# Two hybrid mixer layers, an attention block and a routed expert block

A Trainium2 kernel in raw Bass, and a series of changes to it. Each change is traced through the code, then its result is given.

The kernel keeps 256 tokens of width 1024 in x and runs two mixer layers with an MLP, a second block with neighbourhood, dilated and memory attention, and 32 gated experts. The sync engine streams weight chunks through a ring of four slots, the tensor engine multiplies into eight PSUM banks, and the scalar and vector engines empty the banks and prepare the next operands. Most intermediate tiles are cut from one large buffer, region, whose bytes are reused under different names from phase to phase. Every order is written by hand: each bank has a full and a free semaphore, link makes an engine wait for its own last instruction, and named semaphores join the engines. The experts run in a hardware loop of 16 trips with two experts each, whose waits are computed from the loop index.

## The inputs

The reference program's inputs, by name, type and shape:

~~~text
x: float32 [1, 256, 1024]
norm_mix: float32 [2, 1024]
w_in: float32 [2, 1024, 6856]
qn_dsa: float32 [2, 64]
kn_dsa: float32 [2, 64]
hgrn_lb: float32 [2, 512]
hgrn_onorm: float32 [2, 64]
w_br_sb: float32 [2, 384, 1024]
w_br_dsa: float32 [2, 384, 1024]
w_br_hgrn: float32 [2, 256, 1024]
w_out: float32 [2, 1024, 1024]
norm_mlp: float32 [2, 1024]
w_up: float32 [2, 1024, 4096]
w_down: float32 [2, 4096, 1024]
mem_2: float32 [1, 256, 1024]
g_mix_2: float32 [1, 1024]
w_in_2: float32 [1, 1024, 4096]
qk_gain_2: float32 [1, 3, 2, 64]
na_rpb_2: float32 [1, 8, 15, 31]
t5_table_2: float32 [32, 12]
g_mem_2: float32 [1, 1024]
w_mem_kv_2: float32 [1, 1024, 512]
w_out_2: float32 [1, 1024, 1024]
g_ffn_2: float32 [1, 1024]
w_r1_2: float32 [1, 1024, 4]
b_r1_2: float32 [1, 4]
w_r2_2: float32 [1, 1024, 32]
b_r2_2: float32 [1, 32]
w1_2: float32 [1, 32, 1024, 512]
w3_2: float32 [1, 32, 1024, 512]
w2_2: float32 [1, 32, 512, 1024]
~~~

## The kernel

This version passes the check below. Parts that the changes do not touch are left out, as marked.

~~~python
import math
from contextlib import ExitStack
import numpy as np
import concourse.bass as bass
from concourse import mybir
F32 = mybir.dt.float32
U32 = mybir.dt.uint32
ALU = mybir.AluOpType
ACT = mybir.ActivationFunctionType
AX = mybir.AxisListType
P = 128
T = 256
NT = T // P
D = 1024
KD = D // P
DEPTH = 2
HD = 64
EPS = 1e-6
F_MIN = 1e-12
NEG = -1e30
N_SB, N_DSA, N_IDX, N_HG, HG_DV, HG_CHUNK = 6, 6, 8, 4, 64, 64
SPLITS = [("sq", 384), ("sk", 384), ("sv", 384), ("dq", 384), ("dk", 64), ("dv", 64), ("iq", 512),
          ("ik", 64), ("iw", 8), ("hq", 512), ("hf", 512), ("hi", 256), ("hg", 256),
          ("gsb", 1024), ("gdsa", 1024), ("ghg", 1024)]
COL = {}
# ... lines 26 to 29 left out
D_IN = _at
IDX_SCALE = float((64 * N_IDX) ** -0.5)
TOPK = 64
RH = 18
D_FF = 4 * D
NF = D_FF // P
NA_HEADS, DIL_HPG, DIL_G, MEM_HEADS = 8, 4, 3, 4
IN2 = 4096
GRID = 64
N_EXP, N_GRP, EPG = 32, 4, 8
D_EXP = 512
DIL = ((128, 1), (512, 4), (2048, 16))
SLOTS = 4
MSLOTS = 6
RING = 6
def chunks_of_layer(l):
    c = [("w_in", 0, 8, COL["sq"], 384), ("w_in", 0, 8, COL["sk"], 384), ("w_in", 0, 8, COL["sv"], 384),
         ("w_in", 0, 8, COL["dq"], 512), ("w_in", 0, 8, COL["iq"], 512), ("w_in", 0, 8, COL["ik"], 72),
         ("w_in", 0, 8, COL["hq"], 512), ("w_in", 0, 8, COL["hf"], 512), ("w_in", 0, 8, COL["hi"], 256),
         ("w_in", 0, 8, COL["hg"], 256)]
    c += [("w_in", 0, 8, COL["gsb"] + 512 * j, 512) for j in range(6)]
    c += [("w_br", 0, 8, 512 * j, 512) for j in range(2)]
    c += [("w_out", 0, 8, 512 * j, 512) for j in range(2)]
    c += [("w_up", 0, 8, 512 * j, 512) for j in range(8)]
    c += [("w_down", 1024 * kb, 8, 512 * n, 512) for kb in range(4) for n in range(2)]
    return [(l,) + x for x in c]
def chunks_of_block2():
    c = [("w_mem_kv_2", 0, 8, 0, 512)]
    c += [("w_in_2", 0, 8, 512 * j, 512) for j in range(8)]
    c += [("w_out_2", 0, 8, 512 * j, 512) for j in range(2)]
    return [(0,) + x for x in c]
# ... lines 61 to 95 left out
MIX = mixer_steps()
def attn_steps(n):
    s = []
    for u in range(n + 3):
        for kind, v in (("dl", u), ("dn", u - 1), ("dt", u - 2), ("dp", u - 3)):
            if 0 <= v < n:
                s.append((kind, v))
    return s
class Banks:
    def __init__(self, full, free):
        self.full_sem, self.free_sem = full, free
        self.uses = [0] * 8
        self.turn, self.long_turn = 0, 0
        self.at = {}
    def give(self, key, long=False):
        if long:
            b = RING + self.long_turn % 2
# ... lines 113 to 119 left out
    def bank(self, key):
        return self.at[key][0]
    def full(self, key):
        b, u = self.at[key]
        return self.full_sem[b], u + 1
    def freed(self, key):
        b, u = self.at[key]
        return self.free_sem[b], u + 1
    def before(self, key):
        b, u = self.at[key]
        return self.free_sem[b], u
def build(nc, a, out):
    ctx = ExitStack()
    with ctx:
        ctx.enter_context(nc.allow_non_contiguous_dma(reason="parameter columns of a few KiB"))
        def sb(name, shape, dt=F32):
            return ctx.enter_context(nc.sbuf_tensor(name, shape, dt))
        def sem(name):
            return ctx.enter_context(nc.semaphore(name))
        CW = a["c_main"].shape[1]
# ... lines 140 to 145 left out
        REGION = 27584
        region = sb("region", [P, REGION])
        class Cutter:
            def __init__(self, tile, end, at=0):
                self.tile, self.end, self.at = tile, end, at
            def cut(self, *dims):
                n = math.prod(dims)
                v = self.tile[:, self.at:self.at + n]
                self.at += n
                assert self.at <= self.end, self.at
                if len(dims) == 2:
                    v = v.rearrange("p (a b) -> p a b", a=dims[0])
                elif len(dims) == 3:
                    v = v.rearrange("p (a b c) -> p a b c", a=dims[0], b=dims[1])
                return v
# ... lines 161 to 190 left out
        A = Cutter(region, REGION)
        sqT, skT, sv = A.cut(3, T), A.cut(3, T), A.cut(NT, 384)
        E = [Cutter(region, REGION, 1024 * j).cut(N_HG, T) for j in range(2)]
        dv = A.cut(NT, HD)
        at_RT = A.at
        RT = A.cut(9, T)
        ymul = [Cutter(region, REGION, at_RT + 768 * j).cut(768) for j in range(2)]
        at_R = A.at
        R = A.cut(NT, RH, HD)
        mixT = Cutter(region, REGION, at_R).cut(KD, T)
        hqT = A.cut(N_HG, T)
        at_f = A.at
        fT = A.cut(N_HG, T)
        og, og2 = Cutter(region, REGION, at_f).cut(8, HD), Cutter(region, REGION, at_f + 512).cut(8, HD)
        kT, bT = A.cut(N_HG, T), A.cut(N_HG, T)
        attT, attX = A.cut(N_HG, NT, P), A.cut(N_HG, P)
        hv, hgs = A.cut(NT, T), A.cut(NT, T)
        sbL = [A.cut(384) for _ in range(2)]
        sbA = [A.cut(384) for _ in range(4)]
        at_rel = A.at
        rel = [A.cut(T) for _ in range(2)]
        score, negsel = A.cut(NT, T), A.cut(NT, T)
        osT, odT, ohT = A.cut(3, T), A.cut(3, T), A.cut(2, T)
        prb = [A.cut(T) for _ in range(4)]
        prT = [A.cut(NT, P) for _ in range(3)]
        hsg = [Cutter(region, REGION, at_f + 1024 + 256 * j).cut(T) for j in range(2)]
        gT = A.cut(24, T)
        xn = gT[:, 0:8, :].rearrange("p m t -> p (m t)").rearrange("p (i d) -> p i d", i=NT)
        ra = Cutter(region, REGION, at_rel).cut(896)
        sq14 = ra.rearrange("p (i h d) -> p i h d", i=NT, h=7)
        M = Cutter(region, REGION)
        hid = M.cut(NF, T)
        hrl = [M.cut(T) for _ in range(4)]
        C = Cutter(region, REGION)
        xn2, memT = C.cut(NT, D), C.cut(KD, T)
        PP, kv = C.cut(NT, IN2), C.cut(NT, 512)
        PT = C.cut(24, T)
        na_bias = C.cut(NA_HEADS, 6, GRID)
        dil_bias = C.cut(12, 384)
        xn2_flat = xn2.rearrange("p i d -> p (i d)")
        memT_flat = memT.rearrange("p k t -> p (k t)")
        PT_flat = PT.rearrange("p c t -> p (c t)")
        hT_flat = hT[:, :, :].rearrange("p k t -> p (k t)")
        prb2 = [hT_flat[:, 0:768], hT_flat[:, 768:1536], xn2_flat[:, 0:768], xn2_flat[:, 768:1536]]
        prT2 = [memT_flat[:, 0:768].rearrange("p (s t) -> p s t", s=6),
                memT_flat[:, 768:1536].rearrange("p (s t) -> p s t", s=6),
                PP[:, 0, 2304:3072].rearrange("p (s t) -> p s t", s=6)]
        zero_bias = memT_flat[:, 1536:1792]
        squares = xn2_flat[:, 0:1536]
        t5_onehot, t5_tab = PT_flat[0:32, 0:1536], PT_flat[0:32, 1536:1548]
        t5_mask, t5_rows = PT_flat[0:4, 2048:3584], PT_flat[0:4, 4096:5632]
        def oT2(c):
            return PP[:, c // 4, T * (c % 4):T * (c % 4) + T]
        X = Cutter(region, REGION)
        wslot = [ring[:, j, :, :] for j in range(SLOTS)] + [X.cut(KD, 512) for _ in range(MSLOTS - SLOTS)]
        aT = [X.cut(4, T) for _ in range(2)]
        gate = [X.cut(T) for _ in range(2)]
        sgm = [X.cut(T) for _ in range(2)]
        hm = [X.cut(T) for _ in range(4)]
        xn3 = X.cut(NT, D)
        rl = X.cut(NT, 36)
        grp = [X.cut(NT, N_GRP) for _ in range(6)]
        fine = [X.cut(NT, N_EXP) for _ in range(6)]
        one = [X.cut(NT, 1) for _ in range(12)]
        gateT = X.cut(T)
        zeros = X.cut(P)
        psum = [ctx.enter_context(nc.psum_tensor(f"bank{b}", [P, 512], F32)) for b in range(8)]
        NA_ROW = NA_HEADS * 15 * 31
        na_dram = nc.dram_tensor("na_bias_rows", [GRID, NA_ROW], F32, kind="Internal").ap()
        t5_dram = nc.dram_tensor("t5_bias_rows", [12, P, 512], F32, kind="Internal").ap()
        gate_dram = nc.dram_tensor("gate_rows", [N_EXP, T], F32, kind="Internal").ap()
        bank_full = [sem(f"bank{b}_full") for b in range(8)]
        bank_free = [sem(f"bank{b}_free") for b in range(8)]
        slot_full = [sem(f"slot{j}_full") for j in range(MSLOTS)]
        (down_chunk_used, consts_loaded, x_loaded, params_loaded, eps_set, act_step, dve_step, std_ready,
         rows_normed, log1p_ready, sp_ready, sba_ready, head_sums, head_std, R_ready, sig_ready, f_ready,
         logf_ready, level_exponents, level_exps, level_ready, o_sums, o_std, og_ready, rel_used, rowmax_ready,
         exps_ready, probs_ready, probsT_used, gates_ready, mix_ready, hid_ready, lb_shifted, lb_exps,
         mem_loaded, t5_loaded, t5_masked, t5_stored, bias_loaded, seg_squared, seg_sums, seg_std, seg_normed,
         router_shifted, router_exps, gates_made, gateT_ready, gate_stored, y_step, aT_ready, sig2_ready,
         out_ready, out_stored, na_stored, zeros_set) = [sem(n) for n in (
             "down_chunk_used consts_loaded x_loaded params_loaded eps_set act_step dve_step std_ready "
             "rows_normed log1p_ready sp_ready sba_ready head_sums head_std R_ready sig_ready f_ready "
             "logf_ready level_exponents level_exps level_ready o_sums o_std og_ready rel_used rowmax_ready "
             "exps_ready probs_ready probsT_used gates_ready mix_ready hid_ready lb_shifted lb_exps "
             "mem_loaded t5_loaded t5_masked t5_stored bias_loaded seg_squared seg_sums seg_std seg_normed "
             "router_shifted router_exps gates_made gateT_ready gate_stored y_step aT_ready sig2_ready "
             "out_ready out_stored na_stored zeros_set").split()]
        gate_row = [sem(f"gate_row{j}") for j in range(2)]
        chunks = chunks_of_layer(0) + chunks_of_layer(1) + chunks_of_block2()
        CL, NCH = len(chunks_of_layer(0)), len(chunks)
        arrive, slot_total = [], [0] * MSLOTS
        for n, c in enumerate(chunks):
            slot_total[n % SLOTS] += 16 * (3 if c[1] == "w_br" else 1)
            arrive.append((slot_full[n % SLOTS], slot_total[n % SLOTS]))
        def slot(n):
            return ring[:, n % SLOTS, :, :]
        bk = Banks(bank_full, bank_free)
        last_use = [None] * NCH
        for l in range(DEPTH):
# ... lines 291 to 299 left out
            for s in MIX:
                if s[0] in ("g", "rt", "z", "u", "o", "ix", "hl", "hx", "ho", "oht"):
                    bk.give((l,) + s)
                    if s[0] == "g" and s[1] % 4 == 3:
# ... lines 304 to 307 left out
                elif s[0] == "dp" and s[1] % 4 == 0:
                    bk.give((l, "pair", s[1] // 4), long=True)
            for m in range(KD):
                bk.give((l, "yab", m))
# ... lines 312 to 338 left out
            def __init__(self, tag, first, units, prb, prT, pair_out):
                self.tag, self.first, self.units = tag, first, units
                self.prb, self.prT, self.pair_out = prb, prT, pair_out
# ... lines 342 to 418 left out
        def _(sp):
            sp.dma_start(x[:, :, :], a["x"].rearrange("b (i p) d -> p (b i) d", p=P)).then_inc(x_loaded, 16)
            sp.dma_start(cst[:, :], a["c_main"]).then_inc(consts_loaded, 16)
            for n, (l, name, r0, kt, c0, w) in enumerate(chunks):
                if n >= SLOTS:
                    sp.wait_ge(*last_use[n - SLOTS])
                s = slot(n)
                if name == "w_br":
                    k = 0
                    for part, kk in (("w_br_sb", 3), ("w_br_dsa", 3), ("w_br_hgrn", 2)):
                        src = a[part][l, :, c0:c0 + w].rearrange("(k p) n -> p k n", p=P)
                        sp.dma_start(s[:, k:k + kk, 0:w], src).then_inc(arrive[n][0], 16)
                        k += kk
                else:
                    src = a[name][l, r0:r0 + kt * P, c0:c0 + w].rearrange("(k p) n -> p k n", p=P)
                    sp.dma_start(s[:, 0:kt, 0:w], src).then_inc(arrive[n][0], 16)
            for n in range(NCH - SLOTS, NCH):
                sp.wait_ge(*last_use[n])
            sp.wait_ge(gate_stored, 16)
            with sp.Fori(0, N_EXP // 2) as it:
                for e in range(2):
                    ex = it * 2 + e
                    sp.wait_ge(y_step, it * 2 + (e + 0))
                    sp.dma_start(gate[e], gate_dram[bass.ds(ex, 1), :].broadcast_to([P, T])
                                 ).then_inc(gate_row[e], 16)
                    for j, name in enumerate(("w1_2", "w3_2", "w2_2")):
                        q = 3 * e + j
                        src = a[name][0, bass.ds(ex, 1), :, :].rearrange("e (k p) n -> p (e k) n", p=P)
                        dst = wslot[q]
                        if j == 2:
                            dst = dst.rearrange("p k n -> p (k n)").rearrange("p (k n) -> p k n", k=4)
                        sp.dma_start(dst, src).then_inc(slot_full[q], 16)
        n_params = [0]
        @block.gpsimd
        def _(pool):
            def col(dst, src):
                pool.dma_start(dst, src.rearrange("(k p) -> p k", p=P)).then_inc(params_loaded, 16)
                n_params[0] += 16
            def row(dst, src, w):
                pool.dma_start(dst, src.unsqueeze(0).broadcast_to([P, w])).then_inc(params_loaded, 16)
                n_params[0] += 16
            for l in range(DEPTH):
                col(g_mix[:, l, :], a["norm_mix"][l])
                col(g_mlp[:, l, :], a["norm_mlp"][l])
                col(lbraw[:, l, :], a["hgrn_lb"][l])
                row(qn[:, l, :], a["qn_dsa"][l], HD)
                row(kn[:, l, :], a["kn_dsa"][l], HD)
                row(onorm[:, l, :], a["hgrn_onorm"][l], HD)
            col(g_mix2, a["g_mix_2"][0])
            col(g_mem2, a["g_mem_2"][0])
            col(g_ffn2, a["g_ffn_2"][0])
            for j in range(6):
                row(qkg[:, j, :], a["qk_gain_2"][0, j // 2, j % 2], HD)
            row(rbias[:, 0:N_GRP], a["b_r1_2"][0], N_GRP)
            row(rbias[:, N_GRP:36], a["b_r2_2"][0], N_EXP)
            for dst, name in ((wr[:, :, 0:N_GRP], "w_r1_2"), (wr[:, :, N_GRP:36], "w_r2_2")):
                pool.dma_start(dst, a[name][0].rearrange("(k p) n -> p k n", p=P)).then_inc(params_loaded, 16)
                n_params[0] += 16
            for w in down_done[DEPTH - 1]:
                pool.wait_ge(*w)
            pool.dma_start(xn2, a["mem_2"].rearrange("b (i p) d -> p (b i) d", p=P)).then_inc(mem_loaded, 16)
            pool.dma_start(t5_onehot, a["c_t5"]).then_inc(t5_loaded, 16)
            pool.dma_start(t5_mask, a["c_t5m"]).then_inc(t5_loaded, 16)
            pool.dma_start(t5_tab, a["t5_table_2"]).then_inc(t5_loaded, 16)
            rows, cols = 15, 31
            pool.dma_start(na_dram, a["na_rpb_2"].rearrange("l h r c -> l (h r c)").broadcast_to([GRID, NA_ROW])
                           ).then_inc(na_stored, 16)
            pool.wait_ge(na_stored, 16)
            for r in range(2):
                for h in range(NA_HEADS):
                    src = bass.AP(tensor=na_dram.tensor, offset=(h * rows + 5 - r) * cols + 15,
                                  ap=[[NA_ROW - 1, GRID], [cols, 6], [1, GRID]])
                    pool.dma_start(na_bias[64 * r:64 * r + 64, h, :, :], src).then_inc(bias_loaded, 16)
            pool.wait_ge(t5_masked, DIL_G)
            for g in range(DIL_G):
                pool.dma_start(t5_dram[4 * g:4 * g + 4, :, :],
                               t5_rows[:, 512 * g:512 * g + 512].unsqueeze(1).broadcast_to([4, P, 512])
                               ).then_inc(t5_stored, 16)
            pool.wait_ge(t5_stored, 16 * DIL_G)
            for h in range(12):
                src = bass.AP(tensor=t5_dram.tensor, offset=h * P * 512 + 127, ap=[[511, P], [1, 384]])
                pool.dma_start(dil_bias[:, h, :], src).then_inc(bias_loaded, 16)
            pool.wait_ge(gateT_ready, 1)
            pool.dma_start(gate_dram, gateT[0:N_EXP, :]).then_inc(gate_stored, 16)
            for i in range(NT):
                pool.wait_ge(out_ready, 2 * (i + 1))
                pool.dma_start(out.rearrange("b (i p) d -> p (b i) d", p=P)[:, i, :], x[:, i, :]
                               ).then_inc(out_stored, 16)
            pool.wait_ge(out_stored, 16 * NT)
        BIASES = 16 * (2 * NA_HEADS + 12)
        GATES_IN_LOOP = N_EXP // 2
        @block.tensor
        def _(pe):
            mm, turn = nc.tensor.matmul, nc.tensor.transpose
            def bank_of(key):
                pe.wait_ge(*bk.before(key))
                return psum[bk.bank(key)]
            def full(ins, key):
                ins.then_inc(bank_full[bk.bank(key)], 1)
            def arrived(n):
                pe.wait_ge(*arrive[n])
                return slot(n)
            def wait_freed(keys):
                for k in keys:
                    pe.wait_ge(*bk.freed(k))
            def turn_rows(n):
                _, _, src, (l, name), _, _ = norms[n]
                pe.wait_ge(rows_normed, 2 * (n + 1))
                for k in range(KD):
                    b = bank_of((l, name, k))
                    for i in range(NT):
                        t = turn(b[:, i * P:(i + 1) * P], src[:, i, k * P:(k + 1) * P], ident)
                    full(t, (l, name, k))
                wait_freed([(l, name, k) for k in range(KD)])
            def feature_major(key, w, act):
                b = bank_of(key)
                for k in range(KD):
                    t = mm(b[:, 0:T], w[:, k, :], act[:, k, :], start=(k == 0), stop=(k == KD - 1))
                full(t, key)
            def token_major(key, w, act, i):
                b, cols = bank_of(key), w.shape[2]
                for k in range(KD):
                    t = mm(b[:, 0:cols], act(k)[:, i * P:(i + 1) * P], w[:, k, :],
                           start=(k == 0), stop=(k == KD - 1))
                full(t, key)
            def h_tile(k):
                return hT[:, k, :]
            def attention(at, kind, u):
                segs, i, b0 = at.units[u]
                U = at.first + u
# ... lines 549 to 553 left out
                elif kind == "dt":
                    pe.wait_ge(probs_ready, U + 1)
                    for g in range(len(segs)):
                        b = bank_of((at.tag, "dt", u, g))
# ... lines 558 to 561 left out
                elif kind == "dp":
# ... lines 563 to 571 left out
                    t.then_inc(probsT_used, 1)
            pe.wait_ge(consts_loaded, 16)
            for l in range(DEPTH):
                c0 = l * CL
# ... lines 576 to 592 left out
                for s in MIX:
# ... lines 594 to 598 left out
                    elif kind == "rt":
                        pe.wait_ge(R_ready, l + 1)
                        b, c = bank_of(key), s[1]
                        for i in range(NT):
# ... lines 603 to 605 left out
                    elif kind in ("z", "u"):
# ... lines 607 to 615 left out
                        else:
                            pe.wait_ge(sp_ready, l * N_SB + h + 1)
                            b, L = bank_of(key), sbL[h % 2]
                            mm(b[:, 0:P], kk[:, 0:P], q[:, 0:P], start=True, stop=False)
# ... lines 620 to 626 left out
                    elif kind == "o":
                        pr = s[1]
                        if pr == 0:
                            wait_freed([(l, "sv", 0), (l, "sv", 1)])
                        pe.wait_ge(sba_ready, l * N_SB + 2 * pr + 2)
                        b = bank_of(key)
                        for hh in range(2):
# ... lines 634 to 646 left out
                    elif kind == "hx":
                        pe.wait_ge(level_ready, l * 8 + 1)
                        b = bank_of(key)
                        for h in range(N_HG):
                            t = mm(b[:, P * h:P * h + P], E[0][:, h, 0:P], E[0][:, h, P:T], start=True, stop=True)
                        full(t, key)
                    elif kind == "hl":
                        j, hp = s[1], s[2]
                        if j < 8:
                            pe.wait_ge(level_ready, l * 8 + j + 1)
                        b = bank_of(key)
                        for h in range(2):
# ... lines 659 to 664 left out
                    elif kind == "ho":
                        wait_freed([(l, "hi", 0), (l, "hi", 1), (l, "hx"), (l, "hl", 8, 0), (l, "hl", 8, 1)])
                        b = bank_of(key)
                        for h in range(N_HG):
# ... lines 669 to 674 left out
                    elif kind == "oht":
                        pe.wait_ge(og_ready, l + 1)
                        b = bank_of(key)
                        for i in range(NT):
# ... lines 679 to 686 left out
                for m in range(KD):
# ... lines 688 to 697 left out
                    full(t, (l, "yh", m))
                pe.wait_ge(mix_ready, KD * (l + 1))
                for n in range(2):
                    w = arrived(c0 + 18 + n)
# ... lines 702 to 707 left out
                for kb in range(4):
                    for n in range(2):
                        w = arrived(c0 + 28 + 2 * kb + n)
                        for i in range(NT):
                            key = (l, "down", n, i)
                            b = bank_of(key) if kb == 0 else psum[bk.bank(key)]
                            for k in range(KD):
                                pe.wait_ge(hid_ready, NF * l + 8 * kb + k + 1)
                                t = mm(b[:, :], hid[:, 8 * kb + k, i * P:(i + 1) * P], w[:, k, :],
                                       start=(kb == 0 and k == 0), stop=(kb == 3 and k == KD - 1))
# ... lines 718 to 721 left out
            c0 = DEPTH * CL
            pe.wait_ge(t5_loaded, 48)
            for g in range(DIL_G):
                b = bank_of((2, "t5", g))
# ... lines 726 to 732 left out
            for c in range(8):
                w = arrived(c0 + 1 + c)
                for i in range(NT):
                    token_major((2, "p", c, i), w, h_tile, i)
            pe.wait_ge(seg_normed, len(segments))
            for c, (buf, col) in enumerate(tiles2):
                b = bank_of((2, "pt", c))
# ... lines 740 to 752 left out
            for i in range(NT):
                token_major((2, "router", i), wr, h_tile, i)
            pe.wait_ge(gates_made, 1)
            b = bank_of((2, "gateT"))
            for i in range(NT):
                t = turn(b[0:N_EXP, i * P:(i + 1) * P], fine[5][:, i, :], ident)
            full(t, (2, "gateT"))
            for q in range(4):
                pe.wait_ge(bank_free[4 + q], base[4 + q])
                i, n = q // 2, q % 2
                t = mm(psum[4 + q][:, :], ident, x[:, i, 512 * n:512 * n + 512], start=True, stop=False)
            t.then_inc(y_step, 1)
            with pe.Fori(0, N_EXP // 2) as it:
                for e in range(2):
                    pe.wait_ge(slot_full[3 * e], it * 16 + (slot_total[3 * e] + 16))
                    pe.wait_ge(slot_full[3 * e + 1], it * 16 + (slot_total[3 * e + 1] + 16))
                    for m in range(4):
                        pe.wait_ge(bank_free[m], it * 2 + (base[m] + e))
                        for j in range(2):
                            for k in range(KD):
                                t = mm(psum[m][:, T * j:T * j + T], wslot[3 * e + j][:, k, P * m:P * m + P],
                                       hT[:, k, :], start=(k == 0), stop=(k == KD - 1))
                        t.then_inc(bank_full[m], 1)
                    pe.wait_ge(slot_full[3 * e + 2], it * 16 + (slot_total[3 * e + 2] + 16))
                    w2 = wslot[3 * e + 2].rearrange("p k n -> p (k n)").rearrange("p (k n) -> p k n", k=4)
                    for k in range(4):
                        pe.wait_ge(aT_ready, it * 8 + (4 * e + k + 1))
                        for q in range(4):
                            i, n = q // 2, q % 2
                            t = mm(psum[4 + q][:, :], aT[e][:, k, i * P:(i + 1) * P], w2[:, k, 512 * n:512 * n + 512],
                                   start=False, stop=False)
                    t.then_inc(y_step, 1)
            pe.wait_ge(zeros_set, 1)
            for q in range(4):
                i, n = q // 2, q % 2
                t = mm(psum[4 + q][:, :], zeros, x[:, i, 512 * n:512 * n + 512], start=False, stop=True)
            t.then_inc(y_step, 1)
        @block.scalar
        def _(act):
            A_ = nc.scalar.activation
            steps = [0]
            def link(ins):
                ins.then_inc(act_step, 1)
                steps[0] += 1
                act.wait_ge(act_step, steps[0])
            def read(key):
                act.wait_ge(*bk.full(key))
                return psum[bk.bank(key)]
            def free(ins, key):
                ins.then_inc(bank_free[bk.bank(key)], 1)
            def norm(n):
                src, waits, rows, (l, name), gain, dst = norms[n]
                for w in waits:
                    act.wait_ge(*w)
                for i in range(NT):
                    junk = memT_flat[:, D * i:D * i + D] if n == 4 else rows[:, i, :]
                    t = A_(junk, src[:, i, :], ACT.Square, accum_out=ss[:, i:i + 1])
                link(t)
                A_(sd, ss, ACT.Sqrt, bias=eps_c, scale=1.0 / D).then_inc(std_ready, 1)
                if n == 0:
                    act.wait_ge(params_loaded, n_params[0])
                for k in range(0, KD, 2):
                    free(A_(dst[:, k, :], read((l, name, k))[:, 0:T], ACT.Copy, scale=gain[:, k:k + 1]), (l, name, k))
            def attention(at, kind, u):
                segs, i, b0 = at.units[u]
                U = at.first + u
# ... lines 819 to 830 left out
                elif kind == "dp" and u % 4 == 3:
                    act.wait_ge(probsT_used, U + 1)
                    key = (at.tag, "pair", u // 4)
                    free(A_(at.pair_out(u // 4), psum[bk.bank(key)][:, 0:T], ACT.Copy), key)
            act.wait_ge(eps_set, 1)
            act.wait_ge(lb_shifted, 1)
            A_(lb_e, lb_e, ACT.Exp).then_inc(lb_exps, 1)
            for l in range(DEPTH):
# ... lines 839 to 868 left out
                for s in MIX:
# ... lines 870 to 874 left out
                    elif kind == "z":
# ... lines 876 to 878 left out
                        L = sbL[h % 2]
# ... lines 880 to 911 left out
                for m in range(24):
                    act.wait_ge(*bk.freed((l, "g", m)))
                A_(gT, gT, ACT.Sigmoid).then_inc(gates_ready, 1)
                norm(2 * l + 1)
                for f in range(NF):
# ... lines 917 to 936 left out
            def seg_sqrt(j):
                nh = segments[j][2]
                act.wait_ge(seg_sums, j + 1)
                A_(seg_sd[:, :, 0:nh], seg_ss[:, :, 0:nh], ACT.Sqrt, bias=eps_c, scale=1.0 / HD).then_inc(seg_std, 1)
# ... lines 941 to 958 left out
            with act.Fori(0, N_EXP // 2) as it:
                for e in range(2):
                    for m in range(4):
# ... lines 962 to 966 left out
                        act.wait_ge(bank_full[m], it * 2 + (base[m] + e + 1))
                        A_(sgm[m % 2], psum[m][:, 0:T], ACT.Sigmoid).then_inc(sig2_ready, 1)
        @block.vector
        def _(dve):
            V = nc.vector
            steps = [0]
            def link(ins):
                ins.then_inc(dve_step, 1)
                steps[0] += 1
                dve.wait_ge(dve_step, steps[0])
            def read(key):
                dve.wait_ge(*bk.full(key))
                return psum[bk.bank(key)]
            def free(ins, key):
                ins.then_inc(bank_free[bk.bank(key)], 1)
            def own(key):
                dve.wait_ge(*bk.freed(key))
            def bc(ap, dims):
                return ap.broadcast_to([P] + dims)
            def norm(n):
                src, waits, rows, (l, name), gain, dst = norms[n]
                dve.wait_ge(std_ready, n + 1)
                link(V.reciprocal(rstd, sd))
# ... lines 990 to 1038 left out
            for l in range(DEPTH):
# ... lines 1040 to 1047 left out
                for i in range(NT):
                    t = V.tensor_tensor(sq14[:, i], R[:, i, 0:7, :], R[:, i, 0:7, :], ALU.mult)
                link(t)
                V.tensor_reduce(ss14, sq14, AX.X, ALU.add).then_inc(head_sums, 1)
                for m in range(4):
                    dve.wait_ge(sig_ready, 6 * l + m + 1)
# ... lines 1054 to 1057 left out
                for i in range(NT):
                    t = V.tensor_tensor(R[:, i, 0:7, :], R[:, i, 0:7, :], bc(r14[:, i, :].unsqueeze(2), [7, HD]), ALU.mult)
                link(t)
                for i in range(NT):
                    V.tensor_tensor(R[:, i, 0:N_DSA, :], R[:, i, 0:N_DSA, :],
                                    bc(qn[:, l, :].unsqueeze(1), [N_DSA, HD]), ALU.mult)
                    t = V.tensor_tensor(R[:, i, 6, :], R[:, i, 6, :], kn[:, l, :], ALU.mult)
                link(t)
                link(V.tensor_copy(R[:, :, 7, :], R[:, :, 6, :]))
                a1 = ra[:, 0:288].rearrange("p (i h d) -> p i h d", i=NT, h=RH)
                a2 = ra[:, 288:576].rearrange("p (i h d) -> p i h d", i=NT, h=RH)
                a3 = ra[:, 576:864].rearrange("p (i h d) -> p i h d", i=NT, h=RH)
                x1, x2 = R[:, :, :, 0:8], R[:, :, :, 8:16]
                co = bc(cosT.unsqueeze(2), [NT, RH, 8])
                si = bc(sinT.unsqueeze(2), [NT, RH, 8])
                V.tensor_tensor(a1, x1, co, ALU.mult)
                V.tensor_tensor(a2, x2, si, ALU.mult)
                link(V.tensor_tensor(a3, x1, si, ALU.mult))
                link(V.tensor_tensor(x1, a1, a2, ALU.subtract))
# ... lines 1077 to 1081 left out
                for s in MIX:
# ... lines 1083 to 1085 left out
                    elif kind == "z":
                        h, L = s[1], sbL[s[1] % 2]
                        dve.wait_ge(log1p_ready, l * N_SB + h + 1)
                        free(V.scalar_tensor_tensor(out=L, in0=read(key)[:, 0:384], scalar=0.0, in1=L,
                                                    op0=ALU.max, op1=ALU.add), key)
                        own(key)
                        V.tensor_tensor(L, L, sbmask, ALU.mult).then_inc(sp_ready, 1)
                    elif kind == "u":
# ... lines 1094 to 1096 left out
                        free(V.tensor_tensor(sbA[h % 4], read(key)[:, 0:384], sbneg, ALU.add), key)
                    elif kind == "hp":
                        for m in range(N_HG):
                            dve.wait_ge(*bk.freed((l, "hf", m)))
                            t = V.tensor_scalar(fT[:, m, :], fT[:, m, :], omlb[:, l, m:m + 1], lb[:, l, m:m + 1],
                                                ALU.mult, ALU.add)
                        link(t)
                        link(V.tensor_scalar(kT, fT, -1.0, 1.0, ALU.mult, ALU.add))
                        V.tensor_scalar(fT, fT, F_MIN, None, ALU.max).then_inc(f_ready, 1)
                        link(V.memset(attT, 0.0))
                        dve.wait_ge(logf_ready, l + 1)
                        for m in range(N_HG):
                            t = V.tensor_tensor_scan(bT[:, m, :], scan0, fT[:, m, :], 0.0, ALU.mult, ALU.add)
                        link(t)
                    elif kind == "ix":
                        i, j = s[1], s[2]
                        n = l * 16 + 8 * i + j
                        dve.wait_ge(*bk.freed(key))
                        if j == 0:
                            t = V.tensor_scalar(score[:, i, :], rel[n % 2], iw[:, i, 0:1], None, ALU.mult)
                        else:
                            t = V.scalar_tensor_tensor(out=score[:, i, :], in0=rel[n % 2], scalar=iw[:, i, j:j + 1],
                                                       in1=score[:, i, :], op0=ALU.mult, op1=ALU.add)
# ... lines 1120 to 1132 left out
                    elif kind == "lv":
# ... lines 1134 to 1138 left out
                        else:
                            dve.wait_ge(*bk.full((l, "hl", j - 2, 1)))
                        if j == 0:
                            b4 = bT.rearrange("p h (n c) -> p h n c", c=HG_CHUNK)
# ... lines 1143 to 1148 left out
                            t = V.tensor_tensor(e4[:, :, 3, :], b4[:, :, 3, :], bc(end[:, :, 2, :], [4, HG_CHUNK]), ALU.add)
                        else:
                            half = HG_CHUNK >> (j - 1)
                            m = N_HG * T // (2 * half)
# ... lines 1153 to 1156 left out
                            if j == 1:
                                t = V.tensor_copy(ev[:, :, 1, :], bv[:, :, 1, :])
                            else:
                                t = V.tensor_tensor(ev[:, :, 1, :], bv[:, :, 1, :], end, ALU.subtract)
                        t.then_inc(level_exponents, 1)
                    elif kind == "lm":
                        j, e = s[1], E[s[1] % 2]
                        half = P if j == 0 else HG_CHUNK >> (j - 1)
                        dve.wait_ge(level_exps, l * 8 + j + 1)
                        ev, kv_, qv_ = [z.rearrange("p h t -> p (h t)").rearrange("p (m s c) -> p m s c", s=2, c=half)
                                        for z in (e, kT, hqT)]
                        V.tensor_tensor(ev[:, :, 0, :], ev[:, :, 0, :], kv_[:, :, 0, :], ALU.mult)
                        V.tensor_tensor(ev[:, :, 1, :], ev[:, :, 1, :], qv_[:, :, 1, :], ALU.mult
                                        ).then_inc(level_ready, 1)
                    elif kind == "hl":
                        j, hp = s[1], s[2]
                        dst = attT[:, 2 * hp:2 * hp + 2, :, :].rearrange("p h i t -> p (h i) t")
                        msk = bc(hgmask[:, j - 1, :].unsqueeze(1), [4, P]).bitcast(U32)
                        if j > 1:
                            own((l, "hl", j - 1, hp))
                        free(V.copy_predicated(dst, msk, read(key)[:, :].rearrange("p (m t) -> p m t", m=4)), key)
                    elif kind == "ho":
                        dve.wait_ge(*bk.freed(key))
                        link(V.tensor_tensor(og2, og, og, ALU.mult))
                        V.tensor_reduce(ss8, og2, AX.X, ALU.add).then_inc(o_sums, 1)
                    elif kind == "on":
                        dve.wait_ge(o_std, l + 1)
                        link(V.reciprocal(r8, sd8))
                        link(V.tensor_tensor(og, og, bc(r8.unsqueeze(2), [8, HD]), ALU.mult))
# ... lines 1186 to 1191 left out
                for m in range(KD):
                    y = ymul[m % 2]
                    ga = gT.rearrange("p (b m) t -> p b m t", b=3)
                    free(V.tensor_tensor(y[:, 0:512].rearrange("p (b t) -> p b t", b=2),
                                         read((l, "yab", m))[:, :].rearrange("p (b t) -> p b t", b=2),
                                         ga[:, 0:2, m, :], ALU.mult), (l, "yab", m))
                    free(V.tensor_tensor(y[:, 512:768], read((l, "yh", m))[:, 0:T], ga[:, 2, m, :], ALU.mult),
                         (l, "yh", m))
                    own((l, "yab", m))
                    link(V.tensor_tensor(y[:, 0:T], y[:, 0:T], y[:, T:2 * T], ALU.add))
                    own((l, "yh", m))
                    V.tensor_tensor(mixT[:, m, :], y[:, 0:T], y[:, 512:768], ALU.add).then_inc(mix_ready, 1)
                for n in range(2):
# ... lines 1205 to 1224 left out
            def seg_sum(j):
                buf, col, nh, g, sc, c = segments[j]
                w = nh * HD
                dve.wait_ge(seg_squared, j + 1)
                src = squares[:, 0:NT * w].rearrange("p (i h d) -> p i h d", i=NT, h=nh)
                V.tensor_reduce(seg_ss[:, :, 0:nh], src, AX.X, ALU.add).then_inc(seg_sums, 1)
# ... lines 1231 to 1272 left out
            def top(out_, vals, down, n, mxv, tmp):
                link(V.tensor_reduce(mxv, vals, AX.X, ALU.max))
                link(V.tensor_tensor(tmp, vals, bc(mxv, [NT, n]), ALU.is_equal))
                link(V.tensor_tensor(tmp, tmp, down, ALU.mult))
                link(V.tensor_reduce(one[11], tmp, AX.X, ALU.max))
                link(V.tensor_tensor(out_, tmp, bc(one[11], [NT, n]), ALU.is_equal))
# ... lines 1279 to 1285 left out
            link(t)
            top(fine[1], fine[0], fd, N_EXP, one[1], fine[4])
            link(V.tensor_scalar(fine[2], fine[1], NEG * 10, None, ALU.mult))
            link(V.tensor_tensor(fine[2], fine[2], fine[0], ALU.add))
            top(fine[3], fine[2], fd, N_EXP, one[2], fine[4])
            V.tensor_tensor(one[4], one[2], one[1], ALU.subtract).then_inc(router_shifted, 1)
            dve.wait_ge(router_exps, 1)
# ... lines 1293 to 1295 left out
            link(V.reciprocal(one[7], one[5]))
            link(V.tensor_tensor(one[8], one[7], one[4], ALU.mult))
            link(V.tensor_tensor(fine[1], fine[1], bc(one[7], [NT, N_EXP]), ALU.mult))
            link(V.tensor_tensor(fine[3], fine[3], bc(one[8], [NT, N_EXP]), ALU.mult))
            V.tensor_tensor(fine[5], fine[1], fine[3], ALU.add).then_inc(gates_made, 1)
            t = V.tensor_copy(gateT[0:N_EXP, :], read((2, "gateT"))[0:N_EXP, 0:T])
            free(t, (2, "gateT"))
            own((2, "gateT"))
            V.tensor_copy(gateT[N_EXP:N_EXP + 1, 0:8], gateT[0:1, 0:8]).then_inc(gateT_ready, 1)
            V.memset(zeros, 0.0).then_inc(zeros_set, 1)
            with dve.Fori(0, N_EXP // 2) as it:
                for e in range(2):
                    dve.wait_ge(gate_row[e], it * 16 + 16)
                    dve.wait_ge(y_step, it * 2 + (e + 0))
                    for m in range(4):
                        g = 4 * e + m
                        a_, b_ = psum[m][:, 0:T], psum[m][:, T:2 * T]
                        dve.wait_ge(sig2_ready, it * 8 + (g + 1))
                        V.tensor_tensor(hm[2 * (m % 2)], a_, sgm[m % 2], ALU.mult).then_inc(dve_step, 1)
                        dve.wait_ge(dve_step, it * 8 + (steps[0] + g + 1))
                        V.tensor_tensor(hm[2 * (m % 2) + 1], b_, hm[2 * (m % 2)], ALU.mult).then_inc(bank_free[m], 1)
                        dve.wait_ge(bank_free[m], it * 2 + (base[m] + e + 1))
                        V.tensor_tensor(aT[e][:, m, :], hm[2 * (m % 2) + 1], gate[e], ALU.mult).then_inc(aT_ready, 1)
            dve.wait_ge(y_step, N_EXP + 2)
            for i in range(NT):
                for n in range(2):
                    V.tensor_copy(x[:, i, 512 * n:512 * n + 512], psum[4 + 2 * i + n][:, :]).then_inc(out_ready, 1)
def host_constants():
    p, j = np.arange(P)[:, None], np.arange(P)[None, :]
    f = np.float32
    past = (p < j).astype(f)
    cols = [np.eye(P, dtype=f), -(p >= j).astype(f), -np.ones((P, P), f)]
    sbmask = np.concatenate([past, np.ones((P, P), f), past], axis=1)
# ... lines 1329 to 1342 left out
    cols.append(np.where((k >= c0) & (k < c0 + 16), 0, NEG).astype(f))
    cols.append(np.broadcast_to((N_EXP - np.arange(N_EXP)).astype(f), (P, N_EXP)))
    main = np.ascontiguousarray(np.concatenate(cols, axis=1))
    delta = np.arange(512) - (T - 1)
# ... lines 1347 to 1355 left out
_INS = ['x', 'norm_mix', 'w_in', 'qn_dsa', 'kn_dsa', 'hgrn_lb', 'hgrn_onorm', 'w_br_sb', 'w_br_dsa', 'w_br_hgrn',
        'w_out', 'norm_mlp', 'w_up', 'w_down', 'mem_2', 'g_mix_2', 'w_in_2', 'qk_gain_2', 'na_rpb_2', 't5_table_2',
        'g_mem_2', 'w_mem_kv_2', 'w_out_2', 'g_ffn_2', 'w_r1_2', 'b_r1_2', 'w_r2_2', 'b_r2_2', 'w1_2', 'w3_2', 'w2_2']
def kernel(**inputs):
# ... lines 1360 to 1363 left out
    for name, value in list((n, inputs[n]) for n in _INS) + list(host_constants().items()):
        arrays[f"in_{name}"] = np.ascontiguousarray(value)
        aps[name] = nc.dram_tensor(f"in_{name}", value.shape, F32, kind="ExternalInput").ap()
    out = nc.dram_tensor("out_0", [1, T, D], F32, kind="ExternalOutput").ap()
# ... lines 1368 to 1371 left out
~~~

## The check

Each version is built for the chip and then run in the instruction-level simulator with its race detector on. The run must end, and the outputs must be finite and agree with the reference within bounds. A version can fail by a data race (a PSUM bank conflict among them), a semaphore race, a deadlock, NaN or inf, wrong values, a read of memory that it has not written, or a refusal by the build. The simulator fills memory that was never written with NaN and refuses most reads of bytes that still belong to an earlier tile.

## Change 1, to the kernel above

~~~diff
--- before.py
+++ after.py
@@ -805,7 +805,7 @@
                 for w in waits:
                     act.wait_ge(*w)
                 for i in range(NT):
-                    junk = memT_flat[:, D * i:D * i + D] if n == 4 else rows[:, i, :]
+                    junk = memT_flat[:, 0:D] if n == 4 else rows[:, i, :]
                     t = A_(junk, src[:, i, :], ACT.Square, accum_out=ss[:, i:i + 1])
                 link(t)
                 A_(sd, ss, ACT.Sqrt, bias=eps_c, scale=1.0 / D).then_inc(std_ready, 1)
~~~

With this change both Square activations of the norm with n == 4 put their unused output in memT_flat[:, 0:D], where before each i had its own D columns. Two things are to be checked: whether the two writes of memT_flat[:, 0:D], with no wait between them, are ordered on the scalar engine, and whether no later read needs memT_flat[:, D:2 * D] to have been written here.

`D` is 1024, so at `n == 4` the activations for i = 0 and i = 1 both write the same 1024 columns; of their outputs only the `accum_out` columns, `ss[:, i:i + 1]`, differ. `link(t)` stands after the loop and takes the second activation alone, so its one increment of act_step and its one wait come after both writes. The first activation carries no increment, and nothing that the second could wait for reports its end. The Trainium skill's ScalarE page states that back-to-back ACTIVATEs overlap by about 93 ns, so the place in the queue does not close the first write. The two writes of `memT_flat[:, 0:D]` are unordered, and the second Square is a data race.

The upper half is columns 1024 to 2047 of memT_flat. In `norm`, `junk` appears only as an output; what goes on is `ss`, into `A_(sd, ss, ACT.Sqrt, ...)`. Those bytes also lie inside `hid`, 8192 columns filled in the mixer layers. This place holds. As the squares are discarded, no later value depends on which write lands last; the check's rule is what is broken.

Verdict: it fails with a data race.

Result: the version failed with a data race.

~~~text
RaceCondition: Single-core race (core 0)
WRITE(region) without proper synchronization with prior op WRITE(region) which is Activation instruction #382, but this WRITE is only synchronized with Activation instructions through #381.
Prior Instruction I-5793 : ACT Activation wait:S[mem_loaded]>=16 out=[dt.float32@region_set+2048:[[27584, 128], [1, 1024]], dt.float32@small_set+1:[[512, 128], [1, 1]]] in=[dt.float32@region_set:[[27584, 128], [1, 1024]], 0, 1, 0] func=ActivationFunctionType.Square 
Current Instruction I-5794 : ACT Activation out=[dt.float32@region_set+2048:[[27584, 128], [1, 1024]], dt.float32@small_set+2:[[512, 128], [1, 1]]] in=[dt.float32@region_set+1024:[[27584, 128], [1, 1024]], 0, 1, 0] func=ActivationFunctionType.Square  update:S[act_step]++1
~~~

## Change 2, to the kernel above

~~~diff
--- before.py
+++ after.py
@@ -1103,7 +1103,7 @@
                         link(t)
                         link(V.tensor_scalar(kT, fT, -1.0, 1.0, ALU.mult, ALU.add))
                         V.tensor_scalar(fT, fT, F_MIN, None, ALU.max).then_inc(f_ready, 1)
-                        link(V.memset(attT, 0.0))
+                        V.memset(attT, 0.0)
                         dve.wait_ge(logf_ready, l + 1)
                         for m in range(N_HG):
                             t = V.tensor_tensor_scan(bT[:, m, :], scan0, fT[:, m, :], 0.0, ALU.mult, ALU.add)
~~~

The change issues the memset of attT without link, so it neither increments dve_step nor is waited for at that place. Two things are to be checked: whether the memset of attT is ordered before the first copy_predicated into attT and the tensor engine's reads of it, and whether every later wait on dve_step, the expert loop's included, still matches the increments made.

The memset writes attT, 1024 columns cut directly behind bT. After it come `dve.wait_ge(logf_ready, l + 1)`, four scans that read scan0 and fT and write bT, and `link(t)` on the fourth scan. The copies into attT come later still: the "hl" matmuls of levels 1 to 7 wait for level_ready, which "lm" raises from exponents that "lv" builds out of bT. `link(t)` waits until the fourth scan has finished, and the Trainium skill's PSUM page says that the vector engine's queue is strict FIFO, so that wait also covers the memset issued ahead of it. The tensor engine's "ho" waits for bank_free of `(l, "hl", 8, 0)` and `(l, "hl", 8, 1)`, which the copies themselves raise. The memset is ordered before both.

`link` adds the increment, the count in `steps[0]` and the wait together. Without it "hp" makes three links per layer instead of four, so over two layers dve_step and `steps[0]` both fall by 2. The expert loop waits for `it * 8 + (steps[0] + g + 1)` with g from 0 to 7, and each trip makes eight increments. Every wait still matches.

Verdict: it passes the check.

Result: the version passed the check.

## Change 3, to the kernel above

~~~diff
--- before.py
+++ after.py
@@ -761,7 +761,8 @@
                 pe.wait_ge(bank_free[4 + q], base[4 + q])
                 i, n = q // 2, q % 2
                 t = mm(psum[4 + q][:, :], ident, x[:, i, 512 * n:512 * n + 512], start=True, stop=False)
-            t.then_inc(y_step, 1)
+                if q >= 2:
+                    t.then_inc(y_step, 1)
             with pe.Fori(0, N_EXP // 2) as it:
                 for e in range(2):
                     pe.wait_ge(slot_full[3 * e], it * 16 + (slot_total[3 * e] + 16))
~~~

The change makes the matmuls for q = 2 and q = 3 each increment y_step before the expert loop, where only the last did. Two things are to be checked: whether y_step reaching it * 2 + e implies that the expert two before has finished with gate[e], aT[e] and its wslot buffers, and whether y_step reaching N_EXP + 2 implies that psum[4] to psum[7] are final.

The matmuls for q = 2 and q = 3 now bring y_step to 2 before the loop, and each expert adds 1 after its last w2 matmul, so the end of expert x brings it to x + 3. The sync engine's wait for expert ex asks for ex, which the end of expert ex - 3 supplies, while `gate[e]` was last filled for expert ex - 2. At ex = 2 the wait asks for 2, and the two seed matmuls alone satisfy it before expert 0 has run. The next statement sends a second DMA into `gate[0]`. The loop has no sync wait on gate_row, and the Trainium skill's DMA page says that two DMAs through the same engine are not ordered. The first fill can still be landing: a data race on `gate[0]`. The wslot and `aT[e]` guards slip by the same one expert.

At the end 2 + 32 = 34 equals `N_EXP + 2` before the `zeros` matmuls, which raise y_step to 35. The vector engine may read psum[4] to psum[7] while they write. This second fault comes only after the loop; the first is met at the third expert.

Verdict: it fails with a data race.

Result: the version failed with a data race.

~~~text
RaceCondition: Single-core race (core 0)
WRITE(region) without proper synchronization with prior op WRITE(region) that updates gate_row0 to 16, but this WRITE only waited on gate_row0 >= 0. Both are SDMA packets (numbered per (queue, engine) ring, over the whole run, in the order their producers registered them): prior is packets on HWDGE queue of SP (qSPDynamicHW) engines 0,1,2,3,4,5,6,7,8,9,10,11,12,13,14,15 (#93 on engine 0); current is packets on HWDGE queue of SP (qSPDynamicHW) engines 0,1,2,3,4,5,6,7,8,9,10,11,12,13,14,15 (#101 on engine 0): same ring (engine 0), but no packet from #93 up to (not including) #101 carries DMB or  [cut]
[cut]
~~~
